# A change to a kernel

A Trainium2 kernel in Tile for eight cores. Each change is traced through the code before it is run; then its result is given, and at the end why.

## The reference

~~~python
import jax, jax.numpy as jnp
from jax import lax
import numpy as np
D_MODEL = 2048
BATCH = 1
SEQ = 256
DEPTH = 1
D_POOL = D_MODEL // 2
POOL_WINDOWS = (2, 4, 8, 16)
POOL_GROUPS = len(POOL_WINDOWS)
POOL_GW = D_POOL // POOL_GROUPS
D_HGRN = D_MODEL // 2
HGRN_HEAD_DIM = 128
HGRN_HEADS = D_HGRN // HGRN_HEAD_DIM
CHUNK = 64
D_IN = D_POOL + 4 * D_HGRN + 2 * D_MODEL
D_FF = ((8 * D_MODEL // 3 + 127) // 128) * 128
CONV_WIDTH = 3
PLE_DIM = 256
EPS = 1e-6
kernel_name = "hybrid_pool_hgrn2_gated_block"
def rms_norm(x, w):
    xf = x.astype(jnp.float32)
    y = xf * lax.rsqrt(jnp.mean(xf * xf, axis=-1, keepdims=True) + EPS)
    return (y * w.astype(jnp.float32)).astype(x.dtype)
def multiscale_pool(u, w_mix, scale):
    B, S, _ = u.shape
    uf = u.astype(jnp.float32)
    cs0 = jnp.concatenate([jnp.zeros((B, 1, D_POOL), jnp.float32), jnp.cumsum(uf, axis=1)], axis=1)
    pos = jnp.arange(1, S + 1, dtype=jnp.float32)
    outs = []
    for g, w in enumerate(POOL_WINDOWS):
        c0 = cs0[..., g * POOL_GW:(g + 1) * POOL_GW]
        upper = c0[:, 1:]
        lower = jnp.concatenate([jnp.zeros((B, w - 1, POOL_GW), jnp.float32), c0[:, :S - w + 1]], axis=1)
        cnt = jnp.minimum(pos, float(w))[None, :, None]
        outs.append((upper - lower) / cnt)
    pooled = jnp.stack(outs, axis=2)
    d = (pooled - uf.reshape(B, S, POOL_GROUPS, POOL_GW)).astype(u.dtype)
    y = jnp.einsum('bsgc,gcd->bsgd', d, w_mix).reshape(B, S, D_POOL)
    return y * scale
def hgrn2(q, f_logit, inp, g, lb, norm_w):
    B, S, _ = q.shape
    H, Dh, C = HGRN_HEADS, HGRN_HEAD_DIM, CHUNK
    N = S // C
    f32 = jnp.float32
    lbf = lb.astype(f32)
    fl = f_logit.astype(f32)
    f = lbf + (1.0 - lbf) * jax.nn.sigmoid(fl)
    log_f = jnp.log(f)
    k = (1.0 - lbf) * jax.nn.sigmoid(-fl)
    def to_chunks(t):
        t = t.astype(f32).reshape(B, N, C, H, Dh)
        return jnp.transpose(t, (1, 0, 3, 2, 4))
    qc, kc, vc = to_chunks(q), to_chunks(k), to_chunks(inp)
    bc = jnp.cumsum(to_chunks(log_f), axis=-2)
    mask = jnp.tril(jnp.ones((C, C), dtype=bool))[:, :, None]
    def step(state, xs):
        q_, k_, v_, b_ = xs
        o_inter = jnp.einsum('bhtk,bhkv->bhtv', q_ * jnp.exp(b_), state)
        diff = b_[:, :, :, None, :] - b_[:, :, None, :, :]
        decay = jnp.exp(jnp.where(mask, diff, -jnp.inf))
        scores = jnp.einsum('bhtk,bhtsk,bhsk->bhts', q_, decay, k_)
        o = o_inter + jnp.einsum('bhts,bhsv->bhtv', scores, v_)
        b_last = b_[:, :, -1:, :]
        new_state = jnp.exp(b_last[:, :, 0, :])[..., None] * state + \
            jnp.einsum('bhsk,bhsv->bhkv', k_ * jnp.exp(b_last - b_), v_)
        return new_state, o
    state0 = jnp.zeros((B, H, Dh, Dh), f32)
    _, o = lax.scan(step, state0, (qc, kc, vc, bc))
    o = jnp.transpose(o, (1, 0, 3, 2, 4)).reshape(B, S, H, Dh)
    o = o * lax.rsqrt(jnp.mean(o * o, axis=-1, keepdims=True) + EPS)
    o = o * norm_w.astype(f32).reshape(H, Dh)
    o = o.reshape(B, S, D_HGRN) * jax.nn.silu(g.astype(f32))
    return o.astype(q.dtype)
def causal_depthwise_conv(z, w, b):
    S = z.shape[1]
    zp = jnp.pad(z, ((0, 0), (CONV_WIDTH - 1, 0), (0, 0)))
    y = b
    for j in range(CONV_WIDTH):
        y = y + w[j] * zp[:, j:j + S]
    return y
def setup_float32(seed: int = 0) -> dict:
    key = jax.random.key(0)
    ks = jax.random.split(key, 24)
    f32 = jnp.float32
    def nrm(k, shape, scale):
        return jax.random.normal(k, shape, f32) * scale
    L = DEPTH
    return {
        "x": nrm(ks[0], (BATCH, SEQ, D_MODEL), 1.0),
        "p": nrm(ks[1], (DEPTH, BATCH, SEQ, PLE_DIM), 1.0),
        "ln_mix_w": 1.0 + nrm(ks[2], (L, D_MODEL), 0.02),
        "w_in": nrm(ks[3], (L, D_MODEL, D_IN), D_MODEL ** -0.5),
        "pool_mix_w": nrm(ks[4], (L, POOL_GROUPS, POOL_GW, POOL_GW), POOL_GW ** -0.5),
        "pool_scale": 1.0 + nrm(ks[5], (L, D_POOL), 0.02),
        "hgrn_lb_logits": nrm(ks[6], (DEPTH + 1, D_HGRN), 0.1),
        "hgrn_norm_w": 1.0 + nrm(ks[7], (L, D_HGRN), 0.02),
        "w_branch_a": nrm(ks[8], (L, D_POOL, D_MODEL), D_POOL ** -0.5),
        "w_branch_b": nrm(ks[9], (L, D_HGRN, D_MODEL), D_HGRN ** -0.5),
        "w_out": nrm(ks[10], (L, D_MODEL, D_MODEL), D_MODEL ** -0.5),
        "ln_ffn_w": 1.0 + nrm(ks[11], (L, D_MODEL), 0.02),
        "w_up": nrm(ks[12], (L, D_MODEL, 2 * D_FF), D_MODEL ** -0.5),
        "conv_w": nrm(ks[13], (L, CONV_WIDTH, 2 * D_FF), CONV_WIDTH ** -0.5),
        "conv_b": nrm(ks[14], (L, 2 * D_FF), 0.01),
        "w_down": nrm(ks[15], (L, D_FF, D_MODEL), D_FF ** -0.5),
        "ln_ple_w": 1.0 + nrm(ks[16], (L, D_MODEL), 0.02),
        "w_ple_gate": nrm(ks[17], (L, D_MODEL, D_MODEL), D_MODEL ** -0.5),
        "w_ple": nrm(ks[18], (L, PLE_DIM, D_MODEL), PLE_DIM ** -0.5),
        "ln_final_w": 1.0 + nrm(ks[19], (D_MODEL,), 0.02),
    }
def reference_float32(x, p, ln_mix_w, w_in, pool_mix_w, pool_scale, hgrn_lb_logits, hgrn_norm_w,
              w_branch_a, w_branch_b, w_out, ln_ffn_w, w_up, conv_w, conv_b, w_down,
              ln_ple_w, w_ple_gate, w_ple, ln_final_w):
    lb_all = jnp.cumsum(jax.nn.softmax(hgrn_lb_logits.astype(jnp.float32), axis=0), axis=0)
    split_idx = [D_POOL + j * D_HGRN for j in range(5)] + [D_POOL + 4 * D_HGRN + D_MODEL]
    for i in range(DEPTH):
        h = rms_norm(x, ln_mix_w[i])
        proj = h @ w_in[i]
        u_pool, q, f_logit, inp, g, gate_a, gate_b = jnp.split(proj, split_idx, axis=-1)
        y_a = multiscale_pool(u_pool, pool_mix_w[i], pool_scale[i]) @ w_branch_a[i]
        y_b = hgrn2(q, f_logit, inp, g, lb_all[i], hgrn_norm_w[i]) @ w_branch_b[i]
        merged = jax.nn.sigmoid(gate_a) * y_a + jax.nn.sigmoid(gate_b) * y_b
        x = x + merged @ w_out[i]
        h2 = rms_norm(x, ln_ffn_w[i])
        u = causal_depthwise_conv(h2 @ w_up[i], conv_w[i], conv_b[i])
        u_gate, u_val = jnp.split(u, 2, axis=-1)
        x = x + (jax.nn.silu(u_gate) * u_val) @ w_down[i]
        h3 = rms_norm(x, ln_ple_w[i])
        x = x + jax.nn.sigmoid(h3 @ w_ple_gate[i]) * (p[i] @ w_ple[i])
    return rms_norm(x, ln_final_w)
_drawn_inputs = setup_float32
def setup_float32(seed=0):
    import zlib
    import numpy as np
    out = dict(_drawn_inputs(seed))
    spreads = {}
    factors = {'ln_mix_w': 3.473,
     'pool_scale': 59.1,
     'hgrn_norm_w': 78.232,
     'ln_ffn_w': 14.316,
     'conv_b': 27.988,
     'ln_ple_w': 200.0,
     'ln_final_w': 24.504,
     'w_ple_gate': 22.832,
     'p': 8.0,
     'w_ple': 8.0}
    for name, (base, spread) in spreads.items():
        noise = np.random.default_rng([zlib.crc32(name.encode()), seed]).standard_normal(out[name].shape)
        drawn = base * np.exp(spread * noise) if base else spread * noise
        out[name] = __import__('jax').numpy.asarray(drawn.astype(out[name].dtype))
    for name, factor in factors.items():
        out[name] = (out[name] * factor).astype(out[name].dtype)
    return out
def setup_inputs():
    return {k: jnp.asarray(v).astype(jnp.bfloat16) for k, v in setup_float32(0).items()}
def reference(**inputs):
    out = reference_float32(**{k: v.astype(jnp.float32) for k, v in inputs.items()})
    return jax.tree.map(lambda v: v.astype(jnp.bfloat16), out)
~~~

## The kernel

This version passes the check below.

~~~python
from concourse import mybir
import concourse.bass as bass
from concourse.alu_op_type import AluOpType as ALU
from concourse.masks import make_identity
AF = mybir.ActivationFunctionType
ET = mybir.EngineType
BF = mybir.dt.bfloat16
F32 = mybir.dt.float32
I32 = mybir.dt.int32
U8 = mybir.dt.uint8
R3 = ("core_a", "core_b", "hbm")
GROUPS = [list(range(8))]
EPS = 1e-6
FC = 688
def input_shard_spec():
    return {
        "pool_mix_w": (None, ("core_a", "core_b"), None, "hbm"),
        "pool_scale": (None, R3),
        "hgrn_lb_logits": (None, R3),
        "hgrn_norm_w": (None, R3),
        "w_branch_a": (None, None, R3),
        "w_branch_b": (None, None, R3),
        "w_out": (None, None, R3),
        "ln_ffn_w": (None, R3),
        "w_down": (None, None, R3),
        "ln_ple_w": (None, R3),
        "w_ple_gate": (None, None, R3),
        "w_ple": (None, None, R3),
        "ln_final_w": (R3,),
    }
def kernel(tc, ins, outs):
    nc = tc.nc
    with (
        tc.sbuf_pool(name="sb", bufs=1) as sb,
        tc.sbuf_pool(name="rot", bufs=2) as rot,
        tc.psum_pool(name="pm", bufs=4) as pm,
        tc.psum_pool(name="pt", bufs=2) as pt,
    ):
        ag1 = [sb.tile([128, 8, 256], BF, name=f"ag1{i}") for i in range(2)]
        ag2 = [sb.tile([128, 8, 136], F32, name=f"ag2{h}") for h in range(2)]
        ag3 = [sb.tile([128, 8, 136], F32, name=f"ag3{h}") for h in range(2)]
        ag4 = ag1 + [sb.tile([128, 8, 256], BF, name=f"ag4{j}") for j in range(2, 6)]
        recvs = [*ag1, *ag2, *ag3, *ag4[2:]]
        with (
            tc.manual_schedule(engines={ET.PE, ET.Activation, ET.DVE, ET.Pool, ET.SP}),
            tc.collective(replica_groups=GROUPS, shared_outs=[t[:] for t in recvs], sems=16) as cc,
        ):
            body(tc, nc, ins, outs[0], sb, rot, pm, pt, cc, ag1, ag2, ag3, ag4)
def body(tc, nc, ins, out, sb, rot, pm, pt, cc, ag1, ag2, ag3, ag4):
    V, S, G, T, SP = nc.vector, nc.scalar, nc.gpsimd, nc.tensor, nc.sync
    ag5, ag6 = ag2, ag3
    XY = mybir.AxisListType.XY
    def psum(shape, dt=F32):
        return pm.tile(shape, dt, name="mm", tag="mm")
    def plv(shape, dt=F32):
        return pm.tile(shape, dt, name="lv", tag="lv", bufs=2)
    def ptr(shape, dt=BF):
        return pt.tile(shape, dt, name="tr", tag="tr")
    def b16(t):
        return t[:].bitcast(BF)
    def kx(ag, k):
        return b16(ag)[:, k // 2, (k % 2) * 128:(k % 2) * 128 + 128]
    sems = iter(cc.sems)
    tick = sb.tile([1, 8], F32, name="tick")
    def gather(dst, src):
        s = next(sems)
        cc.remote_dma_broadcast_einops(dst, src, remote_sem=s, repeat="R p f -> S p R f")
        cc.wait_inc(s, 16, acquire=[dst])
        return G.memset(tick[:], 0.0)
    wq = []
    smalls = []
    def wload(o, i, depth=4, after=()):
        d = SP.dma_start(out=o, in_=i)
        if len(wq) >= depth:
            tc.add_manual_dep(
                d.ins, wq[-depth].ins.name,
                mybir.DependencyInfo(mybir.DependencyClass.Sync, mybir.DependencyReason.DATA),
                reason="keep the load queue short")
        for t in after:
            tc.add_manual_dep(
                d.ins, t.ins.name,
                mybir.DependencyInfo(mybir.DependencyClass.Sync, mybir.DependencyReason.DATA),
                reason="exchanges first")
        wq.append(d)
        if smalls:
            o, i = smalls.pop(0)
            SP.dma_start(out=o, in_=i)
    def warm(n):
        pw_ = plv([128, 256])
        for _ in range(n):
            T.matmul(pw_[:], wrm[:, 0:128], wrm[:], start=True, stop=True)
    H = [slice(0, 128), slice(128, 256)]
    ti = sb.tile([128, 128], I32, name="ti", tag="gl")
    si = sb.tile([128, 128], I32, name="si", tag="tg")
    G.iota(ti[:], pattern=[[1, 128]], base=0, channel_multiplier=0)
    G.iota(si[:], pattern=[[0, 128]], base=0, channel_multiplier=1)
    xt = [sb.tile([128, 2048], BF, name=f"xt{h}", tag=f"xt{h}") for h in range(2)]
    for h in range(2):
        for q in range(2):
            wload(xt[h][:, q * 1024:(q + 1) * 1024], ins["x"][0, H[h], q * 1024:(q + 1) * 1024])
    vrow = sb.tile([16, 128], BF, name="vrow")
    S.dma_start(out=vrow[:], in_=ins["ln_mix_w"][0, :].rearrange("(k p) -> k p", p=128))
    lbrow = sb.tile([2, 128], BF, name="lbrow")
    smalls.append((lbrow[:], ins["hgrn_lb_logits"][:, :]))
    pid = SP.partition_id()
    win = ins["w_in"]
    def sect(name, base, width, pieces):
        t = sb.tile([128, 16, width], BF, name=name, tag=name)
        n = 16 // pieces
        for i in range(pieces):
            wload(t[:, i * n:(i + 1) * n, :],
                  win[0, i * n * 128:(i + 1) * n * 128, bass.ds(base, width)].rearrange("(k p) n -> p k n", p=128))
        return t
    def rows(t, src, pieces, *after):
        n = t.shape[1] // pieces
        for i in range(pieces):
            wload(t[:, i * n:(i + 1) * n, :], src[i * n * 128:(i + 1) * n * 128, :].rearrange("(k p) n -> p k n", p=128), after=after)
    w_f = sect("w_f", pid * 128 + 2048, 128, 4)
    w_u = sect("w_u", (pid // 2) * 256, 256, 4)
    vrow2 = sb.tile([6, 128], BF, name="vrow2")
    smalls.append((vrow2[4:5, :], ins["hgrn_norm_w"][:, :]))
    smalls.append((vrow2[5:6, :], ins["pool_scale"][:, :]))
    smalls.append((vrow2[0:2, :], ins["ln_ffn_w"][0, :].rearrange("(k p) -> k p", p=128)))
    smalls.append((vrow2[2:4, :], ins["ln_ple_w"][0, :].rearrange("(k p) -> k p", p=128)))
    w_q = sect("w_q", pid * 128 + 1024, 128, 4)
    wmix = sb.tile([128, 2, 128], BF, name="wmix")
    wload(wmix[:], ins["pool_mix_w"][0, 0].rearrange("(k p) n -> p k n", p=128))
    w_ga = sect("w_ga", pid * 256 + 5120, 256, 4)
    w_i = sect("w_i", pid * 128 + 3072, 128, 4)
    w_g = sect("w_g", pid * 128 + 4096, 128, 4)
    w_gb = sect("w_gb", pid * 256 + 7168, 256, 4)
    wbb = sb.tile([128, 8, 256], BF, name="wbb", tag="wbb")
    rows(wbb, ins["w_branch_b"][0], 2)
    wba = sb.tile([128, 8, 256], BF, name="wba", tag="wba")
    rows(wba, ins["w_branch_a"][0], 2)
    wo = sb.tile([128, 16, 256], BF, name="wo")
    rows(wo[:, 0:8], ins["w_out"][0, 0:1024, :], 2)
    wrm = sb.tile([128, 256], BF, name="wrm")
    V.memset(wrm[:], 0.0)
    warm(12)
    ident = sb.tile([128, 128], BF, name="ident")
    make_identity(nc, ident[:])
    nhalf = sb.tile([128, 2], F32, name="nhalf")
    G.memset(nhalf[:], -0.5)
    t16 = sb.tile([128, 16], F32, name="t16")
    G.iota(t16[:], pattern=[[1, 16]], base=1, channel_multiplier=0, allow_small_or_imprecise_dtypes=True)
    V.tensor_tensor(ti[:], ti[:], si[:], op=ALU.bitwise_xor)
    xr = sb.tile([128, 128], F32, name="xr")
    V.tensor_copy(xr[:], ti[:])
    G.affine_select(out=xr[:], in_=xr[:], pattern=[[1, 128]], compare_op=ALU.is_ge, fill=-1.0, base=0, channel_multiplier=-1)
    identf = sb.tile([128, 128], F32, name="identf")
    make_identity(nc, identf[:])
    onesf = sb.tile([128, 128], F32, name="onesf")
    G.memset(onesf[:], 1.0)
    onec = sb.tile([128, 1], BF, name="onec")
    G.memset(onec[:], 1.0)
    oneb = sb.tile([1, 128], BF, name="oneb")
    G.memset(oneb[:], 1.0)
    crow = sb.tile([24, 2, 128], BF, name="crow")
    G.memset(crow[:], 0.0)
    sd = sb.tile([128, 256], F32, name="sd", tag="sd")
    G.memset(sd[:], 1.0)
    Ssb = sb.tile([128, 2, 128], BF, name="Ssb")
    G.memset(Ssb[:], 0.0)
    msk = {}
    for L in (0, 1, 2, 4, 8, 16, 32, 64):
        m = sb.tile([128, 128], U8, name=f"msk{L}")
        V.tensor_scalar(out=m[:], in0=xr[:], scalar1=float(L), scalar2=None, op0=ALU.is_ge)
        msk[L] = m
    ss = sb.tile([128, 2, 2], F32, name="ss")
    sqd = sb.tile([128, 1024], BF, name="sqd", tag="sqd")
    for h, kk in ((0, 0), (0, 1), (1, 0)):
        S.activation(sqd[:], xt[h][:, kk * 1024:(kk + 1) * 1024], AF.Square, accum_out=ss[:, h, kk:kk + 1])
    vec = sb.tile([128, 26], F32, name="vec")
    lbv = sb.tile([128, 2], F32, name="lbv")
    hT = sb.tile([128, 16, 256], BF, name="hT", tag="hT")
    rs = sb.tile([128, 2], F32, name="rs")
    rsh = sb.tile([128, 2], F32, name="rsh")
    rb1 = sb.tile([128, 256], F32, name="rb1", tag="rb1")
    def pow_rs(dst, ssum, scale, w=1):
        V.tensor_scalar(out=ssum, in0=ssum, scalar1=scale, scalar2=EPS, op0=ALU.mult, op1=ALU.add)
        G.tensor_tensor(dst, ssum, nhalf[:, 0:w], op=ALU.pow)
    def spread_diag(col):
        dg = rot.tile([128, 128], F32, name="dg")
        V.tensor_scalar(out=dg[:], in0=identf[:], scalar1=col, scalar2=None, op0=ALU.mult)
        return dg
    def spread(rb, h, col, dg=None):
        dg = spread_diag(col) if dg is None else dg
        pr = plv([128, 128])
        T.matmul(pr[:], onesf[:], dg[:], start=True, stop=True)
        S.activation(rb[:, H[h]], pr[:], AF.Copy)
    sst = sb.tile([128, 2], F32, name="sst")
    bm = sb.tile([128, 4, 272], BF, name="bm", tag="bm")
    for g in range(4):
        G.memset(bm[:, g, 0:256], 0.5 ** (g + 1))
    G.affine_select(out=bm[:, :, 0:256], in_=bm[:, :, 0:256], pattern=[[0, 4], [1, 256]], compare_op=ALU.is_ge, fill=0.0, base=0, channel_multiplier=-1)
    for g in range(4):
        wn = 2 << g
        o = bm[:, g, 0:256]
        G.affine_select(out=o, in_=o, pattern=[[-1, 256]], compare_op=ALU.is_ge, fill=0.0, base=wn - 1, channel_multiplier=1)
        G.affine_select(out=o, in_=o, pattern=[[1, 256]], compare_op=ALU.not_equal, fill=1.0 / wn - 1.0, base=0, channel_multiplier=-1)
    sqd2 = sb.tile([128, 1024], BF, name="sqd2", tag="sqd2")
    for h in range(2):
        for kk in range(2):
            p = ptr([128, 8, 128]) if h == 0 else psum([128, 8, 128], BF)
            for k in range(8):
                T.transpose(p[:, k, :], xt[h][:, (kk * 8 + k) * 128:(kk * 8 + k + 1) * 128], ident[:])
            if h + kk == 0:
                pv = plv([128, 16], BF)
                T.transpose(pv[:], vrow[:], ident[0:16, 0:16])
                V.tensor_copy(vec[:, 0:16], pv[:])
            ks = kk * 8
            V.tensor_tensor(hT[:, ks:ks + 6, H[h]], p[:, 0:6, :], vec[:, ks:ks + 6].unsqueeze(2).to_broadcast([128, 6, 128]), op=ALU.mult)
            for k in range(6, 8):
                S.activation(hT[:, ks + k, H[h]], p[:, k, :], AF.Copy, scale=vec[:, ks + k:ks + k + 1])
    V.scalar_tensor_tensor(sqd2[:], xt[1][:, 1024:2048], 1.0, xt[1][:, 1024:2048], op0=ALU.mult, op1=ALU.mult, accum_out=ss[:, 1, 1:2])
    V.tensor_tensor(sst[:], ss[:, :, 0], ss[:, :, 1], op=ALU.add)
    pow_rs(rs[:], sst[:], 1.0 / 2048, 2)
    plb = plv([128, 2], BF)
    T.transpose(plb[:], lbrow[:], ident[0:2, 0:2])
    V.tensor_copy(lbv[:], plb[:])
    lbd = sb.tile([128, 1], F32, name="lbd")
    V.tensor_sub(lbd[:], lbv[:, 0:1], lbv[:, 1:2])
    lbt = sb.tile([128, 1], F32, name="lbt")
    S.activation(lbt[:], lbd[:], AF.Tanh, scale=0.5)
    c1 = sb.tile([128, 3], F32, name="c1")
    V.tensor_scalar(out=c1[:, 0:1], in0=lbt[:], scalar1=-0.25, scalar2=0.25, op0=ALU.mult, op1=ALU.add)
    V.tensor_scalar(out=c1[:, 1:2], in0=lbt[:], scalar1=0.25, scalar2=-0.25, op0=ALU.mult, op1=ALU.add)
    V.tensor_scalar(out=c1[:, 2:3], in0=lbt[:], scalar1=0.25, scalar2=0.75, op0=ALU.mult, op1=ALU.add)
    dgs = [spread_diag(rs[:, h:h + 1]) for h in range(2)]
    V.tensor_scalar(out=rsh[:], in0=rs[:], scalar1=0.5, scalar2=None, op0=ALU.mult)
    cinv = sb.tile([128, 4, 16], F32, name="cinv")
    for g in range(4):
        V.tensor_scalar(out=cinv[:, g, :], in0=t16[:], scalar1=float(2 << g), scalar2=None, op0=ALU.min)
    V.reciprocal(cinv[:], cinv[:])
    G.affine_select(out=cinv[:], in_=cinv[:], pattern=[[0, 4], [1, 16]], compare_op=ALU.is_ge, fill=0.0, base=0, channel_multiplier=-1)
    for g in range(4):
        o = cinv[:, g, :]
        G.affine_select(out=o, in_=o, pattern=[[-1, 16]], compare_op=ALU.is_ge, fill=0.0, base=(2 << g) - 1, channel_multiplier=1)
    opid = G.partition_id()
    xo = sb.tile([128, 2, 256], BF, name="xo")
    for h in range(2):
        G.tensor_copy(xo[:, h, :], xt[h][:, bass.ds(opid * 256, 256)])
    def proj(w, c0, o, ks=range(16)):
        for k in ks:
            T.matmul(o, w[:, k, c0:c0 + 128], hT[:, k, :], start=(k == 0), stop=(k == 15))
    def projt(w, o, h, ks=range(16)):
        for k in ks:
            T.matmul(o, hT[:, k, H[h]], w[:, k, :], start=(k == 0), stop=(k == 15))
    p_f = psum([128, 256])
    proj(w_f, 0, p_f[:])
    ut = sb.tile([128, 2, 256], BF, name="ut")
    p_u = psum([128, 2, 256])
    for kk in range(4):
        for h in range(2):
            for k in range(kk * 4, kk * 4 + 4):
                T.matmul(p_u[:, h, :], hT[:, k, H[h]], w_u[:, k, :], start=(h == 0 and k == 0), stop=(h == 1 and k == 15))
    for h in range(2):
        spread(rb1, h, None, dgs[h])
    fl = sb.tile([128, 256], F32, name="fl")
    V.tensor_tensor(fl[:], p_f[:], rb1[:], op=ALU.mult)
    th = sb.tile([128, 256], F32, name="th", tag="th")
    S.activation(th[:], fl[:], AF.Tanh, scale=0.5)
    pd = sb.tile([128, 256], F32, name="pd")
    V.tensor_scalar(out=pd[:], in0=th[:], scalar1=c1[:, 0:1], scalar2=c1[:, 2:3], op0=ALU.mult, op1=ALU.add)
    kb = sb.tile([128, 256], BF, name="kb")
    V.tensor_scalar(out=kb[:], in0=th[:], scalar1=c1[:, 1:2], scalar2=c1[:, 0:1], op0=ALU.mult, op1=ALU.add)
    p_q = psum([128, 256])
    proj(w_q, 0, p_q[:])
    qb = sb.tile([128, 256], BF, name="qb")
    V.tensor_tensor(qb[:], p_q[:], rb1[:], op=ALU.mult)
    def half(t, L, h):
        return t[:].rearrange("p (b h l) -> p b h l", h=2, l=L)[:, :, h, :]
    S01 = sb.tile([128, 128], BF, name="S01")
    abs_ = {}
    tots = {}
    def level_tot(L):
        tots[L] = sb.tile([128, 128 // L], F32, name=f"tot{L}")
        S.activation(tots[L][:].unsqueeze(2), half(pd, L, 1)[:, :, L - 1:L], AF.Copy)
    def level_prep(L):
        ab = sb.tile([128, 256], BF, name=f"ab{L}")
        V.tensor_tensor(half(ab, L, 1), half(qb, L, 1), half(pd, L, 1), op=ALU.mult)
        G.tensor_tensor(half(ab, L, 0), half(kb, L, 0), half(sd, L, 0), op=ALU.mult)
        if L < 128:
            nb = 128 // L
            V.tensor_tensor(half(pd, L, 1), half(pd, L, 1), half(pd, L, 0)[:, :, L - 1:L].to_broadcast([128, nb, L]), op=ALU.mult)
            G.tensor_tensor(half(sd, L, 0), half(sd, L, 0), tots[L][:].unsqueeze(2).to_broadcast([128, nb, L]), op=ALU.mult)
            if L < 64:
                level_tot(2 * L)
        abs_[L] = ab
    def level_mm(L):
        lhs, rhs = (kb, qb) if L == 0 else (abs_[L], abs_[L])
        if L < 128:
            ps = plv([128, 2, 128])
            for i in range(2):
                T.matmul(ps[:, i, :], lhs[:, H[i]], rhs[:, H[i]], start=True, stop=True)
            V.copy_predicated(Ssb[:], msk[L][:].unsqueeze(1).to_broadcast([128, 2, 128]), ps[:])
        else:
            ps = plv([128, 128])
            T.matmul(ps[:], lhs[:, H[0]], rhs[:, H[1]], start=True, stop=True)
            S.activation(S01[:], ps[:], AF.Copy)
    for h in range(2):
        S.activation(ut[:, h, :], p_u[:, h, :], AF.Copy, scale=rs[:, h:h + 1])
    vt = sb.tile([128, 2, 128], BF, name="vt")
    p_ig = [psum([128, 2, 128]) for _ in range(2)]
    def i_mm(h):
        projt(w_i, p_ig[h][:, 0, :], h)
        S.activation(vt[:, h, :], p_ig[h][:, 0, :], AF.Copy, scale=rs[:, h:h + 1])
    gl = sb.tile([128, 2, 128], F32, name="gl", tag="gl")
    tg = sb.tile([128, 2, 128], F32, name="tg", tag="tg")
    def g_mm(h):
        projt(w_g, p_ig[h][:, 1, :], h)
        S.activation(gl[:, h, :], p_ig[h][:, 1, :], AF.Copy, scale=rs[:, h:h + 1])
        S.activation(tg[:, h, :], p_ig[h][:, 1, :], AF.Tanh, scale=rsh[:, h:h + 1])
    p_d = psum([128, 2, 256])
    db = sb.tile([128, 2, 256], BF, name="db")
    pay1 = sb.tile([128, 2, 256], BF, name="pay1")
    pga = psum([128, 2, 256])
    def pool_mm():
        for ct in range(2):
            cs = H[ct]
            T.matmul(p_d[:, ct, 0:16], ut[:, 0, cs], bsel[:, 256:272], start=True, stop=True)
            T.matmul(p_d[:, ct, 16:128], ut[:, 0, cs], bsel[:, 16:128], start=True, stop=True)
            T.matmul(p_d[:, ct, 128:256], ut[:, 0, cs], bsel[:, 128:256], start=True, stop=False)
            T.matmul(p_d[:, ct, 128:256], ut[:, 1, cs], bsel[:, 0:128], start=False, stop=True)
        S.activation(db[:], p_d[:], AF.Copy)
    def mix_mm():
        p_y = psum([128, 256])
        for k in range(2):
            T.matmul(p_y[:], wmix[:, k, :], db[:, k, :], start=(k == 0), stop=(k == 1))
        S.activation(pay1[:, 0, :], p_y[:], AF.Copy, scale=vec[:, 21:22])
    bsel = sb.tile([128, 272], BF, name="bsel")
    gpid = V.partition_id()
    gi = gpid // 2
    def vec2():
        pv2 = ptr([128, 6])
        T.transpose(pv2[:], vrow2[:], ident[0:6, 0:6])
        S.activation(vec[:, 16:22], pv2[:], AF.Copy)
        V.tensor_tensor(bm[:, :, 256:272], cinv[:], identf[:, 0:16].unsqueeze(1).to_broadcast([128, 4, 16]), op=ALU.subtract)
        V.tensor_copy(bsel[:], bm[:, bass.ds(gi, 1), :].squeeze(1))
    def ga_mm(q, cts=(0, 1)):
        for ct in cts:
            for k in range(q * 4, q * 4 + 4):
                T.matmul(pga[:, ct, :], w_ga[:, k, H[ct]], hT[:, k, :], start=(ct == 0 and k == 0), stop=(ct == 1 and k == 15))
    ga_mm(0, (0,))
    fill = [[vec2, lambda: ga_mm(0, (1,)), lambda: ga_mm(1, (0,))], [lambda: ga_mm(1, (1,)), lambda: ga_mm(2, (0,))], [pool_mm, lambda: ga_mm(2, (1,))],
            [mix_mm, lambda: ga_mm(3)], [lambda: i_mm(0)], [lambda: i_mm(1)], [lambda: g_mm(0)], [], [lambda: g_mm(1)]]
    level_tot(1)
    level_prep(1)
    for L in (0, 1, 2, 4, 8, 16, 32, 64, 128):
        if 0 < 2 * L <= 128 and L:
            level_prep(2 * L)
        level_mm(L)
        for f in fill.pop(0):
            f()
        if L == 8:
            gather(ag1[0][:], pay1[:, 0, :])
    gs = sb.tile([128, 2, 128], F32, name="gs", tag="gs")
    V.scalar_tensor_tensor(gs[:], tg[:], 1.0, gl[:], op0=ALU.add, op1=ALU.mult)
    p_o = psum([128, 2, 128])
    T.matmul(p_o[:, 0, :], Ssb[:, 0, :], vt[:, 0, :], start=True, stop=True)
    T.matmul(p_o[:, 1, :], Ssb[:, 1, :], vt[:, 1, :], start=True, stop=False)
    T.matmul(p_o[:, 1, :], S01[:], vt[:, 0, :], start=False, stop=True)
    oss = sb.tile([128, 2], F32, name="oss")
    osq = sb.tile([128, 2, 128], F32, name="osq", tag="osq")
    for i in range(2):
        S.activation(osq[:, i, :], p_o[:, i, :], AF.Square, accum_out=oss[:, i:i + 1])
    ors = sb.tile([128, 2], F32, name="ors")
    pow_rs(ors[:], oss[:], 1.0 / 128, 2)
    yb = sb.tile([128, 2, 128], BF, name="yb")
    for i in range(2):
        V.scalar_tensor_tensor(yb[:, i, :], p_o[:, i, :], ors[:, i:i + 1], gs[:, i, :], op0=ALU.mult, op1=ALU.mult)
    pgb = psum([128, 2, 256])
    proj(w_gb, 0, pgb[:, 0, :])
    p_yb = ptr([128, 2, 128])
    for i in range(2):
        T.transpose(p_yb[:, i, :], yb[:, i, :], ident[:])
    V.tensor_scalar(out=pay1[:, 1, :], in0=p_yb[:].rearrange("p a b -> p (a b)"), scalar1=vec[:, 20:21], scalar2=0.5, op0=ALU.mult, op1=ALU.mult)
    t1 = gather(ag1[1][:], pay1[:, 1, :])
    for j in range(4):
        src = (ins["conv_w"][0, j:j + 1, :] if j < 3 else ins["conv_b"][0:1, :]).rearrange("a (s c) -> a s c", s=2)
        smalls.append((crow[5 * j:5 * j + 5, :, :], src[0, :, bass.ds(pid * FC, 640)].rearrange("s (k p) -> k s p", p=128)))
    for a, n, src in ((20, 3, ins["conv_w"][0]), (23, 1, ins["conv_b"])):
        smalls.append((crow[a:a + n, 0, :].rearrange("a (s c) -> a s c", s=2)[:, :, 0:48],
                       src.rearrange("a (s c) -> a s c", s=2)[:, :, bass.ds(pid * FC + 640, 48)]))
    rows(wo[:, 8:16], ins["w_out"][0, 1024:2048, :], 2, t1)
    proj(w_gb, 128, pgb[:, 1, :])
    tgate = []
    for pg in (pga, pgb):
        t = sb.tile([128, 2, 256], F32, name=f"tgate{len(tgate)}")
        V.tensor_tensor(t[:], pg[:], rb1[:].unsqueeze(1).to_broadcast([128, 2, 256]), op=ALU.mult)
        S.activation(t[:], t[:], AF.Tanh, scale=0.5)
        tgate.append(t)
    p_x = ptr([128, 2, 256])
    for ct in range(2):
        for h in range(2):
            T.transpose(p_x[:, ct, H[h]], xo[:, h, H[ct]], ident[:])
    x1 = sb.tile([128, 2, 256], F32, name="x1")
    S.activation(x1[:], p_x[:], AF.Copy)
    wup = ins["w_up"]
    gcol, vcol = pid * FC, pid * FC + 5504
    w_u1 = [sb.tile([128, 4, 2, 384], BF, name=f"w_u1{i}", tag=("w_u10", "w_u11", "w_u", "w_ga")[i]) for i in range(4)]
    w_u2 = [sb.tile([128, 4, 2, 304], BF, name=f"w_u2{i}", tag=("xt0", "xt1", "w_u22", "w_u23")[i]) for i in range(4)]
    pin = sb.tile([128, 2, 256], BF, name="pin")
    wload(pin[:], ins["p"][0, 0].rearrange("(t p) n -> p t n", p=128))
    wp = sb.tile([128, 2, 256], BF, name="wp", tag="osq")
    wload(wp[:], ins["w_ple"][0].rearrange("(k p) n -> p k n", p=128))
    fw = sb.tile([1, 256], BF, name="fw")
    wload(fw[:], ins["ln_final_w"][:].unsqueeze(0))
    ul = []
    for t, n, o in ((w_u1, 384, 0), (w_u2, 304, 384)):
        for s, b in ((0, gcol), (1, vcol)):
            for i in range(4):
                ul.append((t[i][:, :, s, :], wup[0, i * 512:(i + 1) * 512, bass.ds(b + o, n)].rearrange("(k p) n -> p k n", p=128)))
    def uload(n, *after):
        for _ in range(n):
            wload(*ul.pop(0), after=after)
    uload(1)
    for h in range(2):
        pay2 = sb.tile([128, 256], BF, name=f"pay2{h}")
        for ct in range(2):
            pb = psum([128, 2, 128])
            m = rot.tile([128, 2, 128], F32, name="m", tag="u0")
            for i, (w, j) in enumerate(((wbb, 1), (wba, 0))):
                for r in range(8):
                    T.matmul(pb[:, i, :], w[:, r, H[ct]], ag1[j][:, r, H[h]], start=(r == 0), stop=(r == 7))
            for i, j in ((0, 1), (1, 0)):
                V.scalar_tensor_tensor(m[:, i, :], tgate[j][:, ct, H[h]], 1.0, pb[:, i, :], op0=ALU.add, op1=ALU.mult)
            V.tensor_tensor(pay2[:, H[ct]], m[:, 0, :], m[:, 1, :], op=ALU.add)
        t2 = gather(b16(ag2[h])[:, :, 0:256], pay2[:])
    uload(2, t2)
    p_p = ptr([128, 2, 256])
    for ct in range(2):
        for h in range(2):
            T.transpose(p_p[:, ct, H[h]], pin[:, h, H[ct]], ident[:])
    pT = sb.tile([128, 2, 256], BF, name="pT", tag="tg")
    S.activation(pT[:], p_p[:], AF.Copy)
    pw = sb.tile([128, 2, 256], F32, name="pw", tag="bm")
    fwb = sb.tile([128, 256], F32, name="fwb", tag="gl")
    cv = sb.tile([128, 2, 4, 6], F32, name="cv")
    def ple_mm():
        p_c = ptr([128, 2, 24])
        for s in range(2):
            T.transpose(p_c[:, s, :], crow[:, s, :], ident[0:24, 0:24])
        S.activation(cv[:, :, :, 0:5], p_c[:, :, 0:20].rearrange("p s (a b) -> p s a b", a=4), AF.Copy)
        S.activation(cv[:, :, :, 5:6], p_c[:, :, 20:24].unsqueeze(3), AF.Copy)
        p_w = plv([128, 2, 256])
        for h in range(2):
            for k in range(2):
                T.matmul(p_w[:, h, :], pT[:, k, H[h]], wp[:, k, :], start=(k == 0), stop=(k == 1))
        S.activation(pw[:], p_w[:], AF.Copy, scale=0.5)
        p_fw = plv([128, 256])
        T.matmul(p_fw[:], oneb[:], fw[:], start=True, stop=True)
        S.activation(fwb[:], p_fw[:], AF.Copy)
    def norm_payload(h, x, wcol, name, mms, psums):
        pay = sb.tile([128, 136], F32, name=f"{name}{h}")
        sq = rot.tile([128, 2, 128], BF, name="sq")
        for ct in range(2):
            mms[ct]()
            V.scalar_tensor_tensor(x[:, ct, H[h]], psums[ct][:], 0.5, x[:, ct, H[h]], op0=ALU.mult, op1=ALU.add)
            S.activation(sq[:, ct, :], x[:, ct, H[h]], AF.Square)
            V.tensor_scalar(out=b16(pay)[:, ct * 128:(ct + 1) * 128], in0=x[:, ct, H[h]], scalar1=vec[:, wcol + ct:wcol + ct + 1], scalar2=None, op0=ALU.mult)
        mms[2]()
        pq = plv([128, 1])
        for ct in range(2):
            T.matmul(pq[:], sq[:, ct, :], onec[:], start=(ct == 0), stop=(ct == 1))
        V.tensor_copy(pay[:, 128:136], pq[:].to_broadcast([128, 8]))
        return pay
    def col_rstd(ag, name, n=1):
        ssq = rot.tile([128, 1], F32, name="ssq")
        V.tensor_reduce(out=ssq[:], in_=ag[:, :, 128:128 + n], axis=XY, op=ALU.add)
        rc = sb.tile([128, 1], F32, name=name)
        pow_rs(rc[:], ssq[:], 1.0 / 2048)
        return rc
    rb3 = sb.tile([128, 256], F32, name="rb3", tag="rb1")
    pos = [[psum([128, 128]) for _ in range(2)] for _ in range(2)]
    def out_mm(h, ct):
        for k in range(16):
            T.matmul(pos[h][ct][:], wo[:, k, H[ct]], kx(ag2[h], k), start=(k == 0), stop=(k == 15))
    pay3 = norm_payload(0, x1, 16, "pay3", (lambda: out_mm(0, 0), lambda: out_mm(0, 1), lambda: out_mm(1, 0)), pos[0])
    t3 = gather(ag3[0][:], pay3[:])
    uload(1, t3)
    pay3 = norm_payload(1, x1, 16, "pay3", (lambda: None, lambda: out_mm(1, 1), ple_mm), pos[1])
    t3 = gather(ag3[1][:], pay3[:])
    uload(len(ul), t3)
    wd = []
    wdv = ins["w_down"][0].rearrange("(r c) n -> c r n", c=FC)
    for j in range(6):
        n = 128 if j < 5 else 48
        t = sb.tile([128, 8, 256], BF, name=f"wd{j}", tag=("w_f", "w_q", "w_i", "w_g", "hT", "wd5")[j])
        for i in range(2):
            wload(t[0:n, i * 4:(i + 1) * 4], wdv[j * 128:j * 128 + n, i * 4:(i + 1) * 4], 3)
        wd.append(t)
    zt = [sb.tile([128, 258], F32, name=f"z{i}") for i in range(4)]
    for z in zt:
        V.memset(z[:, 0:2], 0.0)
    w_ur = sb.tile([128, 16, 112], BF, name="w_ur")
    V.memset(w_ur[:, :, 48:64], 0.0)
    nz = [0]
    def up(lhs, pz, hs=(0, 1)):
        for h in hs:
            for k in range(16):
                T.matmul(pz[:, H[h]], lhs(k), kx(ag3[h], k), start=(k == 0), stop=(k == 15))
    def conv(pz, m, s, ct, post=None):
        z = zt[nz[0] % 4]
        nz[0] += 1
        V.tensor_tensor(z[0:m, 2:258], pz[0:m, :], rb3[0:m, :], op=ALU.mult)
        if post:
            post()
        u = rot.tile([128, 256], F32, name=f"u{nz[0] % 2}")
        S.activation(u[0:m, :], z[0:m, 2:258], AF.Identity, scale=cv[0:m, s, 2, ct:ct + 1], bias=cv[0:m, s, 3, ct:ct + 1])
        V.scalar_tensor_tensor(u[0:m, :], z[0:m, 1:257], cv[0:m, s, 1, ct:ct + 1], u[0:m, :], op0=ALU.mult, op1=ALU.add)
        V.scalar_tensor_tensor(u[0:m, :], z[0:m, 0:256], cv[0:m, s, 0, ct:ct + 1], u[0:m, :], op0=ALU.mult, op1=ALU.add)
        return u
    sgs = {}
    def silu2(j, ug, m):
        sg = sb.tile([128, 256], F32, name=f"sgk{j}", tag=f"sgk{(0, 1, 2, 0, 1, 2)[j]}")
        sgs[j] = sg
        S.activation(sg[0:m, :], ug, AF.Tanh, scale=0.5)
        return lambda: V.scalar_tensor_tensor(sg[0:m, :], sg[0:m, :], 1.0, ug, op0=ALU.add, op1=ALU.mult)
    def glu(j, uv, m):
        pay4 = sb.tile([128, 256], BF, name=f"pay4{j}")
        def post():
            V.tensor_tensor(pay4[0:m, :], sgs[j][0:m, :], uv, op=ALU.mult)
            return gather(ag4[j][0:m], pay4[0:m, :])
        return post
    def wcol(j, s):
        if j < 3:
            return lambda k: w_u1[k // 4][:, k % 4, s, j * 128:(j + 1) * 128]
        return lambda k: w_u2[k // 4][:, k % 4, s, (j - 3) * 128:(j - 2) * 128]
    post = None
    pzs = [psum([128, 256]) for _ in range(2)]
    for h in range(2):
        for j in range(2):
            up(wcol(j, 0), pzs[j], (h,))
        spread(rb3, h, col_rstd(ag3[h], f"rc3{h}")[:])
    for st in ("g0", "g1", "g2", "v0", "v1", "v2", "g3", "g4", "v3", "r5", "v4"):
        j, kind = int(st[1]), st[0]
        pz = pzs[j] if st in ("g0", "g1") else psum([128, 256])
        if kind == "r":
            up(lambda k: w_ur[:, k, :], pz[0:112])
        elif st not in ("g0", "g1"):
            up(wcol(j, "gv".index(kind)), pz)
        if kind == "r":
            u = conv(pz, 112, 0, 5, post)
            silu2(5, u[0:48, :], 48)()
            post = glu(5, u[64:112, :], 48)
        elif kind == "g":
            u = conv(pz, 128, 0, j, post)
            post = silu2(j, u[:], 128)
        else:
            u = conv(pz, 128, 1, j, post)
            post = glu(j, u[:], 128)
        if st == "v2":
            for i in range(4):
                for s in range(2):
                    G.tensor_copy(w_ur[:, i * 4:i * 4 + 4, s * 64:s * 64 + 48], w_u2[i][:, :, s, 256:304])
    t4 = post()
    wg = [sb.tile([128, 8, 256], BF, name=f"wg{i}", tag=("wba", "wbb")[i]) for i in range(2)]
    for i in range(2):
        rows(wg[i], ins["w_ple_gate"][0, i * 1024:(i + 1) * 1024, :], 2, t4)
    UNITS = (0, 1, 2, 3, 5, 4)
    x2 = x1
    pdn = {}
    def down(h, ct, js=UNITS):
        if (h, ct) not in pdn:
            pdn[h, ct] = psum([128, 128]) if h == 0 else ptr([128, 128], F32)
        for j in js:
            n = 128 if j < 5 else 48
            for r in range(8):
                T.matmul(pdn[h, ct][:], wd[j][0:n, r, H[ct]], ag4[j][0:n, r, H[h]], start=(j == 0 and r == 0), stop=(j == 4 and r == 7))
    x2t = sb.tile([128, 2, 256], F32, name="x2t", tag="sqd")
    def finish_down(h, first, mid):
        pay5 = norm_payload(h, x2, 18, "pay5", (first, lambda: down(h, 1, LATE), mid), [pdn[h, 0], pdn[h, 1]])
        gather(ag5[h][:], pay5[:])
    def x2_tok(h):
        p2 = plv([128, 256])
        for ct in range(2):
            T.matmul(p2[:, H[ct]], x2[:, ct, H[h]], identf[:], start=True, stop=True)
        S.activation(x2t[:, h, :], p2[:], AF.Copy)
    pgs = {}
    def gate_mm(h, ks=range(16)):
        if h not in pgs:
            pgs[h] = psum([128, 256])
        for k in ks:
            T.matmul(pgs[h][:], kx(ag5[h], k), wg[k // 8][:, k % 8, :], start=(k == 0), stop=(k == 15))
    rchs = {}
    def gate_rc(h):
        rc = col_rstd(ag5[h], f"rc5{h}")
        rch = sb.tile([128, 1], F32, name=f"rch{h}")
        V.tensor_scalar(out=rch[:], in0=rc[:], scalar1=0.5, scalar2=None, op0=ALU.mult)
        rchs[h] = rch
    pay6 = [sb.tile([128, 136], F32, name=f"pay6{h}") for h in range(2)]
    for h in range(2):
        G.memset(pay6[h][:, 130:136], 0.0)
    def gate_post(h):
        tl = rot.tile([128, 256], F32, name="tl", tag="sg")
        x3 = rot.tile([128, 256], F32, name="x3", tag="u0")
        for c in H:
            S.activation(tl[:, c], pgs[h][:, c], AF.Tanh, scale=rchs[h][:])
        for c in H:
            V.scalar_tensor_tensor(tl[:, c], tl[:, c], 1.0, pw[:, h, c], op0=ALU.add, op1=ALU.mult)
        for i, c in enumerate(H):
            V.tensor_tensor(x3[:, c], tl[:, c], x2t[:, h, c], op=ALU.add)
            S.activation(tl[:, c], x3[:, c], AF.Square, accum_out=pay6[h][:, 128 + i:129 + i])
        for c in H:
            V.tensor_tensor(b16(pay6[h])[:, c], x3[:, c], fwb[:, c], op=ALU.mult)
    def final(h):
        rc = col_rstd(ag6[h], f"rc6{h}", 2)
        ot = sb.tile([128, 8, 256], BF, name=f"ot{h}", tag=("w_u22", "w_u23")[h])
        for a, b, e in ((0, 2, V), (2, 4, V), (6, 8, S), (4, 6, V)):
            if e is V:
                V.tensor_scalar(out=ot[:, a:b, :], in0=b16(ag6[h])[:, a:b, 0:256], scalar1=rc[:], scalar2=None, op0=ALU.mult)
            else:
                S.activation(ot[:, a:b, :], b16(ag6[h])[:, a:b, 0:256], AF.Copy, scale=rc[:])
            SP.dma_start(out=out[0, H[h], a * 256:b * 256], in_=ot[:, a:b, :].rearrange("p a b -> p (a b)"))
    EARLY, LATE = UNITS[:3], UNITS[3:]
    for h in range(2):
        for ct in range(2):
            down(h, ct, EARLY)
    finish_down(0, lambda: down(0, 0, LATE), lambda: down(1, 0, LATE))
    finish_down(1, lambda: None, lambda: warm(5))
    gate_rc(0)
    x2_tok(0)
    x2_tok(1)
    gate_mm(0)
    warm(3)
    gate_rc(1)
    gate_post(0)
    gather(ag6[0][:], pay6[0][:])
    gate_mm(1)
    gate_post(1)
    gather(ag6[1][:], pay6[1][:])
    final(0)
    final(1)
~~~

## The check

Each version is built for the chip and then run in the instruction-level simulator with its race detector on. The run must end, and the outputs must be finite and agree with the reference within bounds. A version can fail by a data race, a semaphore race, a deadlock, NaN or inf, wrong values, a read of memory that it has not written, or a refusal by the build. The simulator fills memory that was never written with NaN and refuses most reads of bytes that still belong to an earlier tile. Tile gives a tile its slot at its first write; tiles of one tag take their slots in the order in which the code first writes them, while other ready work may be reordered; a deadlock over slots is found when the kernel is built. The race detector takes semaphore waits and drains, with what follows from them, as order. Queue order serves between TensorE's matmuls and transposes, except in the row-tile case below; on another engine it does not order a compute instruction's write after an earlier compute instruction's read, whatever the distance. It also counts as data races, when nothing orders them, two engines on one PSUM bank and 32-partition quadrant, reads included; two matmuls from different row tiles of one tiling mode into one bank and quadrant; and two Pool instructions in which different Q7 cores both read or both write the same 16 partitions, the cores being counted from each operand's start partition. A wait on an engine's compute instruction covers its earlier compute instructions. Most reads of SBUF or PSUM bytes last written under another tensor's name are refused, padding included.

## Change 1, to the kernel above

~~~diff
--- before.py
+++ after.py
@@ -115,8 +115,8 @@
         n = t.shape[1] // pieces
         for i in range(pieces):
             wload(t[:, i * n:(i + 1) * n, :], src[i * n * 128:(i + 1) * n * 128, :].rearrange("(k p) n -> p k n", p=128), after=after)
+    w_u = sect("w_u", (pid // 2) * 256, 256, 4)
     w_f = sect("w_f", pid * 128 + 2048, 128, 4)
-    w_u = sect("w_u", (pid // 2) * 256, 256, 4)
     vrow2 = sb.tile([6, 128], BF, name="vrow2")
     smalls.append((vrow2[4:5, :], ins["hgrn_norm_w"][:, :]))
     smalls.append((vrow2[5:6, :], ins["pool_scale"][:, :]))
@@ -134,7 +134,6 @@
     wba = sb.tile([128, 8, 256], BF, name="wba", tag="wba")
     rows(wba, ins["w_branch_a"][0], 2)
     wo = sb.tile([128, 16, 256], BF, name="wo")
-    rows(wo[:, 0:8], ins["w_out"][0, 0:1024, :], 2)
     wrm = sb.tile([128, 256], BF, name="wrm")
     V.memset(wrm[:], 0.0)
     warm(12)
@@ -247,14 +246,14 @@
     def projt(w, o, h, ks=range(16)):
         for k in ks:
             T.matmul(o, hT[:, k, H[h]], w[:, k, :], start=(k == 0), stop=(k == 15))
-    p_f = psum([128, 256])
-    proj(w_f, 0, p_f[:])
     ut = sb.tile([128, 2, 256], BF, name="ut")
     p_u = psum([128, 2, 256])
     for kk in range(4):
         for h in range(2):
             for k in range(kk * 4, kk * 4 + 4):
                 T.matmul(p_u[:, h, :], hT[:, k, H[h]], w_u[:, k, :], start=(h == 0 and k == 0), stop=(h == 1 and k == 15))
+    p_f = psum([128, 256])
+    proj(w_f, 0, p_f[:])
     for h in range(2):
         spread(rb1, h, None, dgs[h])
     fl = sb.tile([128, 256], F32, name="fl")
@@ -377,13 +376,7 @@
         T.transpose(p_yb[:, i, :], yb[:, i, :], ident[:])
     V.tensor_scalar(out=pay1[:, 1, :], in0=p_yb[:].rearrange("p a b -> p (a b)"), scalar1=vec[:, 20:21], scalar2=0.5, op0=ALU.mult, op1=ALU.mult)
     t1 = gather(ag1[1][:], pay1[:, 1, :])
-    for j in range(4):
-        src = (ins["conv_w"][0, j:j + 1, :] if j < 3 else ins["conv_b"][0:1, :]).rearrange("a (s c) -> a s c", s=2)
-        smalls.append((crow[5 * j:5 * j + 5, :, :], src[0, :, bass.ds(pid * FC, 640)].rearrange("s (k p) -> k s p", p=128)))
-    for a, n, src in ((20, 3, ins["conv_w"][0]), (23, 1, ins["conv_b"])):
-        smalls.append((crow[a:a + n, 0, :].rearrange("a (s c) -> a s c", s=2)[:, :, 0:48],
-                       src.rearrange("a (s c) -> a s c", s=2)[:, :, bass.ds(pid * FC + 640, 48)]))
-    rows(wo[:, 8:16], ins["w_out"][0, 1024:2048, :], 2, t1)
+    rows(wo, ins["w_out"][0], 4, t1)
     proj(w_gb, 128, pgb[:, 1, :])
     tgate = []
     for pg in (pga, pgb):
@@ -401,12 +394,6 @@
     gcol, vcol = pid * FC, pid * FC + 5504
     w_u1 = [sb.tile([128, 4, 2, 384], BF, name=f"w_u1{i}", tag=("w_u10", "w_u11", "w_u", "w_ga")[i]) for i in range(4)]
     w_u2 = [sb.tile([128, 4, 2, 304], BF, name=f"w_u2{i}", tag=("xt0", "xt1", "w_u22", "w_u23")[i]) for i in range(4)]
-    pin = sb.tile([128, 2, 256], BF, name="pin")
-    wload(pin[:], ins["p"][0, 0].rearrange("(t p) n -> p t n", p=128))
-    wp = sb.tile([128, 2, 256], BF, name="wp", tag="osq")
-    wload(wp[:], ins["w_ple"][0].rearrange("(k p) n -> p k n", p=128))
-    fw = sb.tile([1, 256], BF, name="fw")
-    wload(fw[:], ins["ln_final_w"][:].unsqueeze(0))
     ul = []
     for t, n, o in ((w_u1, 384, 0), (w_u2, 304, 384)):
         for s, b in ((0, gcol), (1, vcol)):
@@ -415,7 +402,12 @@
     def uload(n, *after):
         for _ in range(n):
             wload(*ul.pop(0), after=after)
-    uload(1)
+    for j in range(4):
+        src = (ins["conv_w"][0, j:j + 1, :] if j < 3 else ins["conv_b"][0:1, :]).rearrange("a (s c) -> a s c", s=2)
+        smalls.append((crow[5 * j:5 * j + 5, :, :], src[0, :, bass.ds(pid * FC, 640)].rearrange("s (k p) -> k s p", p=128)))
+    for a, n, src in ((20, 3, ins["conv_w"][0]), (23, 1, ins["conv_b"])):
+        smalls.append((crow[a:a + n, 0, :].rearrange("a (s c) -> a s c", s=2)[:, :, 0:48],
+                       src.rearrange("a (s c) -> a s c", s=2)[:, :, bass.ds(pid * FC + 640, 48)]))
     for h in range(2):
         pay2 = sb.tile([128, 256], BF, name=f"pay2{h}")
         for ct in range(2):
@@ -428,30 +420,14 @@
                 V.scalar_tensor_tensor(m[:, i, :], tgate[j][:, ct, H[h]], 1.0, pb[:, i, :], op0=ALU.add, op1=ALU.mult)
             V.tensor_tensor(pay2[:, H[ct]], m[:, 0, :], m[:, 1, :], op=ALU.add)
         t2 = gather(b16(ag2[h])[:, :, 0:256], pay2[:])
-    uload(2, t2)
-    p_p = ptr([128, 2, 256])
-    for ct in range(2):
-        for h in range(2):
-            T.transpose(p_p[:, ct, H[h]], pin[:, h, H[ct]], ident[:])
-    pT = sb.tile([128, 2, 256], BF, name="pT", tag="tg")
-    S.activation(pT[:], p_p[:], AF.Copy)
-    pw = sb.tile([128, 2, 256], F32, name="pw", tag="bm")
-    fwb = sb.tile([128, 256], F32, name="fwb", tag="gl")
+        uload(1 + h, t2)
     cv = sb.tile([128, 2, 4, 6], F32, name="cv")
-    def ple_mm():
+    def conv_mm():
         p_c = ptr([128, 2, 24])
         for s in range(2):
             T.transpose(p_c[:, s, :], crow[:, s, :], ident[0:24, 0:24])
         S.activation(cv[:, :, :, 0:5], p_c[:, :, 0:20].rearrange("p s (a b) -> p s a b", a=4), AF.Copy)
         S.activation(cv[:, :, :, 5:6], p_c[:, :, 20:24].unsqueeze(3), AF.Copy)
-        p_w = plv([128, 2, 256])
-        for h in range(2):
-            for k in range(2):
-                T.matmul(p_w[:, h, :], pT[:, k, H[h]], wp[:, k, :], start=(k == 0), stop=(k == 1))
-        S.activation(pw[:], p_w[:], AF.Copy, scale=0.5)
-        p_fw = plv([128, 256])
-        T.matmul(p_fw[:], oneb[:], fw[:], start=True, stop=True)
-        S.activation(fwb[:], p_fw[:], AF.Copy)
     def norm_payload(h, x, wcol, name, mms, psums):
         pay = sb.tile([128, 136], F32, name=f"{name}{h}")
         sq = rot.tile([128, 2, 128], BF, name="sq")
@@ -480,7 +456,7 @@
     pay3 = norm_payload(0, x1, 16, "pay3", (lambda: out_mm(0, 0), lambda: out_mm(0, 1), lambda: out_mm(1, 0)), pos[0])
     t3 = gather(ag3[0][:], pay3[:])
     uload(1, t3)
-    pay3 = norm_payload(1, x1, 16, "pay3", (lambda: None, lambda: out_mm(1, 1), ple_mm), pos[1])
+    pay3 = norm_payload(1, x1, 16, "pay3", (lambda: None, lambda: out_mm(1, 1), conv_mm), pos[1])
     t3 = gather(ag3[1][:], pay3[:])
     uload(len(ul), t3)
     wd = []
@@ -556,10 +532,33 @@
                 for s in range(2):
                     G.tensor_copy(w_ur[:, i * 4:i * 4 + 4, s * 64:s * 64 + 48], w_u2[i][:, :, s, 256:304])
     t4 = post()
+    pin = sb.tile([128, 2, 256], BF, name="pin")
+    wload(pin[:], ins["p"][0, 0].rearrange("(t p) n -> p t n", p=128))
+    wp = sb.tile([128, 2, 256], BF, name="wp", tag="osq")
+    wload(wp[:], ins["w_ple"][0].rearrange("(k p) n -> p k n", p=128))
+    fw = sb.tile([1, 256], BF, name="fw")
+    wload(fw[:], ins["ln_final_w"][:].unsqueeze(0))
     wg = [sb.tile([128, 8, 256], BF, name=f"wg{i}", tag=("wba", "wbb")[i]) for i in range(2)]
     for i in range(2):
         rows(wg[i], ins["w_ple_gate"][0, i * 1024:(i + 1) * 1024, :], 2, t4)
     UNITS = (0, 1, 2, 3, 5, 4)
+    pT = sb.tile([128, 2, 256], BF, name="pT", tag="tg")
+    pw = sb.tile([128, 2, 256], F32, name="pw", tag="bm")
+    fwb = sb.tile([128, 256], F32, name="fwb", tag="gl")
+    def ple_mm():
+        p_p = plv([128, 2, 256], BF)
+        for ct in range(2):
+            for h in range(2):
+                T.transpose(p_p[:, ct, H[h]], pin[:, h, H[ct]], ident[:])
+        S.activation(pT[:], p_p[:], AF.Copy)
+        p_w = plv([128, 2, 256])
+        for h in range(2):
+            for k in range(2):
+                T.matmul(p_w[:, h, :], pT[:, k, H[h]], wp[:, k, :], start=(k == 0), stop=(k == 1))
+        S.activation(pw[:], p_w[:], AF.Copy, scale=0.5)
+        p_fw = plv([128, 256])
+        T.matmul(p_fw[:], oneb[:], fw[:], start=True, stop=True)
+        S.activation(fwb[:], p_fw[:], AF.Copy)
     x2 = x1
     pdn = {}
     def down(h, ct, js=UNITS):
@@ -621,6 +620,7 @@
     finish_down(0, lambda: down(0, 0, LATE), lambda: down(1, 0, LATE))
     finish_down(1, lambda: None, lambda: warm(5))
     gate_rc(0)
+    ple_mm()
     x2_tok(0)
     x2_tok(1)
     gate_mm(0)
~~~

### Trace

1. Hunks in order.
   - `w_u` section loads now precede `w_f` loads (tags `w_u`, `w_f`).
   - `rows(wo[:, 0:8], …, 2)` is removed early.
   - `p_u` matmuls now precede `p_f` matmuls (PSUM tag `mm`).
   - The six `crow` entries in `smalls` leave this place, and `wo` is loaded whole in 4 pieces after `t1`.
   - The `pin`, `wp`, `fw` loads are removed here.
   - `uload(1)` is removed, and the six `smalls.append` calls for `crow` stand there instead.
   - `uload(2, t2)` becomes `uload(1 + h, t2)` inside the `h` loop. `ple_mm` is cut down to `conv_mm`, which builds `cv` from `crow`.
   - The `mms[2]` argument becomes `conv_mm`.
   - `pin`, `wp`, `fw` loads and a new `ple_mm` (PSUM tag `lv`, tags `tg`, `bm`, `gl`, `osq`) appear after `t4`.
   - `ple_mm()` is called after `gate_rc(0)`.

2. `w_u` before `w_f`. Each is 4 loads through `wload`. Before them `smalls` holds only `lbrow`, appended after the four `x` loads; the first `w_u` load pops it. The four `vrow2` entries are appended next and the four `w_q` loads pop all four. The queue is then empty, as it was before the change, and `lbrow` still gets written ahead of `T.transpose(plb[:], lbrow[:], …)`.

3. `p_u` before `p_f`: could a slot of `mm` (4 slots) be waited on in a cycle? First writes run: two transposes at `h == 1`, then `p_u`, `p_f`, `p_q`, `pga`, `p_d`, `p_y`. `p_q` and `pga` take the two transpose slots, whose readers are the `hT` writes. `p_d` and `p_y` need slots freed by readers such as `S.activation(ut[:, h, :], p_u…)` and `V.tensor_tensor(fl[:], p_f[:], …)`. Both readers stand earlier in the code than those writes, and neither depends on `p_d` or `p_y`. No cycle. In the `p_u` bank, `start` is only at `h == 0 and k == 0`, and `p_f` is in another bank, so that `start` leaves the bits of `p_u` alone.

4. `wo`: 4 pieces of 4 row blocks cover rows 0 to 15, `i*n*128` from 0 to 2047, all with `after=(t1,)`. The first read is `out_mm(0, 0)`, later in the code, and the tile name is still `wo`. `t1` is the Pool memset after `cc.wait_inc`; nothing before `t1` needs `wo`. SP waits there, but the later work that SP feeds (`w_u1`, `crow`) lies behind it. Closed. These four loads find `smalls` empty, so they pop nothing.

5. The `crow` entries. A `smalls` entry becomes a DMA only when a later `wload` runs `smalls.pop(0)`, one per load. How many loads now stand between the six appends and the reader `T.transpose(p_c[:, s, :], crow[:, s, :], …)`?
   - In the version before, the first ones were: `wo` 2, `pin` 1, `wp` 1, `fw` 1, `uload(1)` 1. That is six, so all six entries were issued before the reader.
   - Now, in order: `uload(1, t2)` at `h = 0` pops `j = 0` (rows 0-4). `uload(2, t2)` at `h = 1` pops `j = 1` (rows 5-9) and `j = 2` (rows 10-14).
   - `uload(1, t3)` after the first `pay3` gather pops `j = 3` (rows 15-19).
   - Next comes `norm_payload(1, …, conv_mm)`, whose `mms[2]()` issues the transposes of `crow`.
   Four entries are popped. The two left are rows 20-22 (`conv_w` tail) and row 23 (`conv_b` tail). They are popped by the first two loads of `uload(len(ul), t3)`, with `len(ul)` = 16 − 4 = 12, after `conv_mm`.

6. What does `conv_mm` find in rows 20-23? `G.memset(crow[:], 0.0)` fills all 24 partitions, both `s`, under the same name. So this is no unwritten read and no NaN: the bytes are zero. The dependencies follow the code's order, so the late DMAs wait for the transposes as writes after reads. This is ordered, not a race. Does that wait hang? SP would wait on PE transposes that need `ag2`, `wo` and `crow` rows 0-19, all issued earlier; no cycle.

7. Following the zeros: `S.activation(cv[:, :, :, 5:6], p_c[:, :, 20:24].unsqueeze(3), AF.Copy)` gives `cv[:, 0, 0..3, 5] = 0`. `cv` is never written again. Stage `"r5"` calls `conv(pz, 112, 0, 5, post)`: the Identity activation has scale 0 and bias 0, and the two taps multiply by 0, so `u` is 0 for all 112 partitions. `silu2(5, …)` gives tanh(0) = 0, then (0 + 1)·0 = 0. `pay4[5]` is 0 on every core, and `ag4[5]` is all zeros.

8. Size of the loss: `down` for `j = 5` covers 48 channels on each of 8 cores, 384 of 5504, about 7 % of the feed-forward channels. With `ln_ffn_w` scaled by 14.3, gate and value are of order 14, so their products are of order 100; w_down sums them to a contribution at least comparable to the rest of `x`. Dropping 7 % of the terms is roughly a quarter of that contribution in root-mean-square. It then goes through `x2`, the gate and the final norm, so it is far from rounding size.

9. The moved `ple_mm`. `pin`, `wp`, `fw` are loaded after `t4` and before `ple_mm()`. `wp` reuses `osq`, last read or written by the Square activations. `pT` follows `tg`, `fwb` follows `gl`, `pw` follows `bm`, whose readers (`gs`, `bsel`) are long past. In tag `lv` (2 slots) `p_p`, `p_w`, `p_fw` each have an Activation reader right behind them. `p_p` is BF, 1 KiB, matching the dtype of `pin` for the transpose. `pw` and `fwb` are first read in `gate_post(0)`, after the call. Nothing fails here.

10. In `tr`, removing the old `p_p` leaves `p_x`, `p_c`, then two `pdn` tiles for `h == 1`; `p_c` is released by the two `cv` copies. The inner `uload(1 + h, t2)` makes SP wait for the first exchange before `w_u1` loads, with nothing in that exchange waiting on SP. Closed.

11. Forecast: the only fault is the count of step 5, and it holds on every schedule because the code order fixes it. The run should end with finite outputs that lack the last 48 convolution channels of every core, beyond a reasonable bound.

Verdict before the run: it gives wrong values (chance of passing: 4 in 100).

### Result

The version gave wrong values.

~~~text
AssertionError: relative error 1.874681e-01 > 2e-2
assert 0.18746811114646075 < 0.02
~~~

## Trying a fix

Step 5 found this fault: `crow` rows 20-23 are still zero when `conv_mm` transposes them. The message's 1.874681e-01, against the bound 2e-2, fits the lost feed-forward channels of steps 7 and 8. The two queued entries must be issued before that transpose.

~~~diff
--- before.py
+++ after.py
@@ -457,4 +457,7 @@
     t3 = gather(ag3[0][:], pay3[:])
     uload(1, t3)
+    while smalls:
+        o, i = smalls.pop(0)
+        SP.dma_start(out=o, in_=i)
     pay3 = norm_payload(1, x1, 16, "pay3", (lambda: None, lambda: out_mm(1, 1), conv_mm), pos[1])
     t3 = gather(ag3[1][:], pay3[:])
~~~

The loop issues the two left entries after the fourth pop and before `conv_mm`, so the transposes read all 24 rows loaded. `t3` there is the first exchange of `ag3`, which needs nothing from `conv_mm`, so SP's wait closes no cycle. Two small DMAs follow each other without a `wload` between them, into disjoint rows and with no new tile. A second value error hidden behind the first is the remaining, small risk. Chance of passing: 92 in 100.

The patched version passed the check.

The run confirms that issuing all six `crow` entries ahead of `conv_mm` cures the fault; the patched version was not run on a chip. The change stays whole, and only the one-entry-per-load pacing of the last two is given up. Appending before `rows(wo, ins["w_out"][0], 4, t1)` would also give enough pops. The forecast's "`t3` there is the first exchange of `ag3`" is false: it is the `G.memset` that `gather` returns.

## Why change 1 failed

The rule comes from the code: a `smalls` entry becomes a DMA only when a later `wload` runs `smalls.pop(0)`, one entry per load. Before the change the six loads of `wo`, `pin`, `wp`, `fw` and `uload(1)` behind the appends protected the transposes.

A chip would compute the same wrong values, because the program itself reads the zeros (not run).

The trace in hindsight. The forecast was right, and for the true cause. Step 5 decided it, with the count of pops against entries; steps 6 and 7 carried the zeros to `pay4`. The counts recompute.

Step 10 is false where it says the change "makes SP wait for the first exchange". `t2` is the `G.memset` that `gather` returns, and `cc.wait_inc` executes nothing, so SP waits only for that Pool memset, not for arrival.

Step 8's size was an estimate; the reported error agrees with "far from rounding size" but does not test the estimate's parts. The patched version keeps the moved `ple_mm`, the `wo` loads and the swapped `p_u` and `p_f`, and passed with them together, though no run tested any of them alone. No step rested on left-out lines.

To carry over. When a change moves loads that drain a side list one entry per call, count the calls between the appends and the first read of the listed bytes; where the buffer was preset by a memset, a short count gives finite wrong values rather than a refused read.
